# A change to a kernel

A Trainium2 kernel in Tile. Each change is traced through the code before it is run; then its result is given, and at the end why.

## The inputs

From the reference program:

~~~python
D_MODEL = 1024
BATCH = 1
SEQ = 256
DEPTH = 2
CHUNK = 64
HEAD_DIM = 64
EPS = 1e-6
ATTN_HEADS = 8
ATTN_WIDTH = ATTN_HEADS * HEAD_DIM
LEFT_CHUNKS = 8
BAND_CHUNKS = LEFT_CHUNKS + 1
BAND_LEN = BAND_CHUNKS * CHUNK
MAX_REL = 128
REL_TABLE = MAX_REL + CHUNK
SSM_WIDTH = D_MODEL // 4
SSM_GROUP = 16
SSM_GROUPS = SSM_WIDTH // SSM_GROUP
SSM_STATE = 64
DT_MIN = 1e-3
DT_MAX = 1e-1
RET_HEADS = 4
RET_WIDTH = RET_HEADS * HEAD_DIM
ROPE_BASE = 10000.0
MIX_WIDTH = ATTN_WIDTH + SSM_WIDTH + RET_WIDTH
IN_WIDTH = 3 * ATTN_WIDTH + SSM_WIDTH + 4 * RET_WIDTH
N_GROUPS = 4
EXPERTS_PER_GROUP = 8
N_EXPERTS = N_GROUPS * EXPERTS_PER_GROUP
TOP_K = 2
EXPERT_FF = 256
kernel_name = "hybrid_streaming_encoder_hmoe"
~~~

The reference program's inputs, by name, type and shape:

~~~text
x: float32 [1, 256, 1024]
c: float32 [1, 1024]
norm1_g: float32 [2, 1024]
norm2_g: float32 [2, 1024]
w_ada: float32 [2, 1024, 6144]
b_ada: float32 [2, 6144]
w_in: float32 [2, 1024, 2816]
attn_rel_bias: float32 [2, 8, 192]
ssm_a_re: float32 [2, 16, 64]
ssm_a_im: float32 [2, 16, 64]
ssm_log_dt: float32 [2, 16]
ssm_b_re: float32 [2, 16, 64, 16]
ssm_b_im: float32 [2, 16, 64, 16]
ssm_c_re: float32 [2, 16, 16, 64]
ssm_c_im: float32 [2, 16, 16, 64]
ssm_d: float32 [2, 256]
ssm_w_glu: float32 [2, 256, 256]
ssm_b_glu: float32 [2, 256]
ret_gn_g: float32 [2, 256]
w_out: float32 [2, 1024, 1024]
moe_w_group: float32 [2, 1024, 4]
moe_b_group: float32 [2, 4]
moe_w_expert: float32 [2, 1024, 32]
moe_b_expert: float32 [2, 32]
moe_w_gate: float32 [2, 32, 1024, 256]
moe_w_up: float32 [2, 32, 1024, 256]
moe_w_down: float32 [2, 32, 256, 1024]
final_g: float32 [1024]
~~~

## The kernel

This version passes the check below. Parts that the changes do not touch are left out, as marked.

~~~python
import collections
import contextlib
import numpy as np
import concourse.bacc as bacc
import concourse.bass as bass
import concourse.tile as tile
from concourse import mybir
from concourse.bass_utils import run_bass_kernel_spmd
F32 = mybir.dt.float32
F32R = mybir.dt.float32r
BF16 = mybir.dt.bfloat16
I32 = mybir.dt.int32
AF = mybir.ActivationFunctionType
ALU = mybir.AluOpType
AX = mybir.AxisListType
L = 2
S = 256
D = 1024
NE = 32
CAP = 64
EPS = 1e-6
# ... lines 22 to 27 stand in the diff
        out[n] = (o, o + w)
        o += w
# ... lines 30 to 39 stand in the diff
    with tc.tile_pool(name="cp", bufs=1) as cp, tc.tile_pool(name="ring", bufs=NW) as ring, \
            tc.tile_pool(name="pp", bufs=2, space=bass.MemoryType.PSUM) as pp:
        cnt = [0]
        def nm(s):
            cnt[0] += 1
# ... lines 45 to 51 stand in the diff
        @contextlib.contextmanager
        def phase(name):
            with tc.tile_pool(name=nm(name), bufs=1, reuse_waits="tile") as a, \
                    tc.tile_pool(name=nm(name), bufs=1, reuse_waits="tile") as b:
                now[:] = name, a, b
                yield
        def sb(shape, tag, dt=F32):
            name, a, b = now
            return (a if tag in FIRST[name] else b).tile(shape, dt, name=nm(tag), tag=tag, bufs=BUFS[name].get(tag, 1))
        def tagged(tag):
            return lambda shape, dt=F32: sb(shape, tag, dt)
        b4, b2, y2, b1_ = (tagged(t) for t in ("b4", "b2", "y2", "b1"))
        def big(dt=F32):
            return sb([128, 2048], "big", dt)
        def early(dt=F32):
            return sb([128, 2048], "early", dt)
        def ps(tag):
            return pp.tile([128, 512], F32, name=nm(tag), tag=tag, bufs=2)
        def wload(src, t=None):
            if t is None:
                t = ring.tile([128, 2048], F32, name=nm("w"), tag="w")
            SP.dma_start(t, src)
            return t
        def dump(name, ap):
            if dbg is not None and name in dbg:
                SP.dma_start(O[name], ap)
        def load_ada(l, g):
            return [wload(I["w_ada"][l, k * 128:(k + 1) * 128, g * 2048:(g + 1) * 2048]) for k in range(8)]
        def load_ada_slot(l, g, k, t=None):
            return wload(I["w_ada"][l, k * 128:(k + 1) * 128, g * 2048:(g + 1) * 2048], t)
        ahead = {}
        def load_win(l, i):
            return ahead.pop((l, i), None) or wload(I["win"][l, i])
        def load_wout(l, j):
            t = ring.tile([128, 2048], F32, name=nm("w"), tag="w")
            SP.dma_start(t.rearrange("p (k n) -> p k n", k=2),
                         I["w_out"][l, j * 256:(j + 1) * 256].rearrange("(k p) n -> p k n", p=128))
# ... lines 89 to 106 stand in the diff
        ada0 = load_ada(0, 0)
        x = cp.tile([128, 2, 1024], F32, name="x")
        A.dma_start(x, I["x"].rearrange("o (t p) d -> p (o t) d", p=128))
        par, prb = {}, {}
        def load_par(l, eng):
            par[l] = sb([128, NPAR], "par")
            eng.dma_start(par[l], I["par"][l])
        def load_prb(l, eng):
            prb[l] = cp.tile([128, NPRB], F32, name=f"prb{l}", tag="prb")
            eng.dma_start(prb[l], I["prb"][l])
        load_prb(0, A)
        def C(n):
            return cst[:, CST[n][0]:CST[n][1]]
        def Pm(l, n):
            if n in PRB:
                return prb[l][:, PRB[n][0]:PRB[n][1]]
            if n in PAR:
                return par[l][:, PAR[n][0]:PAR[n][1]]
            w = (CST[n][1] - CST[n][0]) // L
            return cst[:, CST[n][0] + l * w:CST[n][0] + (l + 1) * w]
        ident = C("ident")
# ... lines 128 to 132 left out
        V.tensor_copy(tri_bf, C("tri"))
        th = cp.tile([128, 8], F32, name="cth")
        A.activation(th, C("c"), AF.Tanh, scale=0.5)
        c1 = cp.tile([128, 8], F32, name="cc1")
        V.scalar_tensor_tensor(c1, th, 1.0, C("c"), op0=ALU.add, op1=ALU.mult)
        V.tensor_scalar(c1, c1, 0.5, None, op0=ALU.mult)
        modT = [cp.tile([128, 48], F32, name=f"modT{l}") for l in range(L)]
        def ada_mm(acc, k, w):
            for t in range(4):
                PE.matmul(acc[32 * t:32 * t + 32, :], c1[:, k:k + 1].to_broadcast([128, 32]), w[:, t * 512:(t + 1) * 512],
                          start=(k == 0), stop=(k == 7), tile_position=(0, 32 * t))
        def ada(l, g, wt):
            acc = ps("ac")
# ... lines 146 to 149 left out
        def ada_slot(l, j):
            g, k = 1 + j // 8, j % 8
            if k == 0:
                ada_acc[l, g] = ps("ac")
            acc = ada_acc[l, g]
            w = ahead.pop((l, "ada", j), None) or load_ada_slot(l, g, k)
# ... lines 156 to 158 left out
        def ada_row(acc):
            row = y2([128, 512])
            A.activation(row, acc, AF.Copy)
            return row
        def ada_finish(l, g, row):
            tp = ps("tr")
            for f in range(4):
                PE.transpose(tp[:, f * 128:(f + 1) * 128], row[:, f * 128:(f + 1) * 128], ident)
            V.tensor_tensor(modT[l][:, g * 16:(g + 1) * 16].rearrange("p (t f) -> p t f", t=4),
                            tp.rearrange("p (f t r) -> p t f r", f=4, t=4)[:, :, :, 0],
                            Pm(l, "bada")[:, g * 16:(g + 1) * 16].rearrange("p (t f) -> p t f", t=4), op=ALU.add)
        def mod(l, i):
            return modT[l][:, i * 8:(i + 1) * 8]
        def gate_row(l, i, dst, h):
            p = ps("tr")
            for f in range(4):
                col = modT[l][:, i * 8 + h * 4 + f:i * 8 + h * 4 + f + 1]
                PE.matmul(p[:, f * 128:(f + 1) * 128], col.to_broadcast([128, 128]), ident, start=True, stop=True)
            A.activation(dst[:, h * 512:(h + 1) * 512], p, AF.Copy)
        def rsqrt(v, w, tag):
            y = sb([128, w], tag + "y")
            G.tensor_tensor(y, v, mhalf[:, :w], op=ALU.pow)
            t = sb([128, w], tag + "t")
            V.tensor_tensor(t, y, y, op=ALU.mult)
# ... lines 183 to 199 stand in the diff
            MAGIC = 12582912.0
            V.tensor_scalar(dst, src, scale, MAGIC, op0=ALU.mult, op1=ALU.add)
            V.tensor_scalar(dst, dst, -MAGIC, None, op0=ALU.add)
        LN2H, LN2L = 0.693359375, -2.12194440e-4
        COEF = [1.0 / 5040, 1.0 / 720, 1.0 / 120, 1.0 / 24, 1.0 / 6, 0.5, 1.0]
        def expm1(src, w, tag):
            xx = sb([128, w], tag + "x")
            V.tensor_scalar(xx, src, -87.3, 88.0, op0=ALU.max, op1=ALU.min)
# ... lines 208 to 233 left out
        C2 = float(np.float32(TWO_PI - 6.28125).view(np.uint32) & np.uint32(0xFFFFF000))
        C2 = float(np.uint32(np.float32(TWO_PI - 6.28125).view(np.uint32) & np.uint32(0xFFFFF000)).view(np.float32))
        C3 = float(np.float32(TWO_PI - C1 - C2))
        PI = 3.1415925
        def mod2pi(dst, src, n):
            round_(n, src, 1.0 / TWO_PI)
            V.scalar_tensor_tensor(dst, n, -C1, src, op0=ALU.mult, op1=ALU.add)
            V.scalar_tensor_tensor(dst, n, -C2, dst, op0=ALU.mult, op1=ALU.add)
            V.scalar_tensor_tensor(dst, n, -C3, dst, op0=ALU.mult, op1=ALU.add)
            V.tensor_scalar(dst, dst, PI, -PI, op0=ALU.min, op1=ALU.max)
        def sincos(sn, cs, ang, half, neg=False):
            A.activation(sn, ang, AF.Sin, scale=(-1.0 if neg else 1.0))
            A.activation(half, ang, AF.Sin, scale=0.5)
# ... lines 247 to 255 left out
        def s5_prep():
            ldt = C("ldt")
            _, dt = expm1(ldt, 16, "e1")
            live = sb([128, 16], "live")
# ... lines 260 to 262 left out
            V.tensor_tensor(zr, C("are"), dt, op=ALU.mult)
# ... lines 264 to 271 left out
            cs = sb([128, 16], "pcs")
# ... lines 273 to 279 left out
            m2 = sb([128, 16], "m2")
            t = sb([128, 16], "m2t")
            V.tensor_tensor(m2, C("are"), C("are"), op=ALU.mult)
# ... lines 283 to 286 left out
            V.tensor_tensor(t, nr, C("are"), op=ALU.mult)
# ... lines 288 to 290 left out
            V.tensor_tensor(t, ni, C("are"), op=ALU.mult)
# ... lines 292 to 297 left out
            t16 = C("t16")[:, None, :].to_broadcast([128, 16, 16])
# ... lines 299 to 305 left out
        def s5_layer_prep(l):
# ... lines 307 to 311 left out
            for q in range(2):
                b1 = b1_([128, 8, 32])
                b2 = b1_([128, 8, 32])
# ... lines 315 to 318 left out
                p = ps("tr")
# ... lines 320 to 329 left out
        def s5(l, prep, uT, yT):
            E_, z_, end = {}, {}, {}
            def tables(st):
# ... lines 333 to 339 left out
                gs = crs_s[:, q, :].unsqueeze(2).to_broadcast([128, 16, 16])
# ... lines 341 to 348 left out
            def inner(st0):
                bus = [ps("sc").rearrange("p (h s) -> p h s", h=2) for _ in range(2)]
                for c in range(2):
                    for i, bu in enumerate(bus):
                        o, h = 32 * ((st0 + i) % 4), st0 // 4
                        PE.matmul(bu[:, c], prep[0][c][o:o + 32, h, :], uT[o:o + 32, h, :], start=True, stop=True,
                                  tile_position=(o, 0))
                for i, bu in enumerate(bus):
                    scan(st0 + i, bu)
            def scan(st, bu):
                q = l * 8 + st
                E = E_.pop(st)
                m1 = b2([128, 2, 256])
                m2 = b2([128, 2, 256])
# ... lines 363 to 375 left out
            def outer(st):
# ... lines 377 to 380 left out
                dst = end["y"][o:o + 32, st // 4, :]
# ... lines 382 to 414 left out
        def attention(l, qT, kT, v, bias, yT):
            bv = bias.rearrange("p (h k) -> p h k", h=8)
            s_, p_, o_ = {}, {}, {}
            def scores(hp):
                scs = [ps("sc") for _ in range(2)]
                for a, b, q0, k1 in ((0, 256, 128, 256), (256, 384, 0, 128)):
                    for j, sc in enumerate(scs):
                        o = slice(64 * j, 64 * j + 64)
                        PE.matmul(sc[:, a:b], qT[o, hp, q0:q0 + 128], kT[o, hp, 0:k1], start=True, stop=True,
                                  tile_position=(64 * j, 0))
# ... lines 425 to 439 left out
            def turn(h):
                s = s_.pop(h)
                tp = ps("tr")
# ... lines 443 to 447 left out
            def mix(h):
                hp, o = h // 2, 64 * (h % 2)
                if h % 2 == 0:
                    o_[hp] = ps("ac")
                op, pT = o_[hp], p_.pop(h)
                hc = slice(h * 64, h * 64 + 64)
                PE.matmul(op[o:o + 64, 0:256], v[:, 0, hc], pT[:, 0:256], start=True, stop=False,
                          tile_position=(0, o), skip_group_check=True)
                PE.matmul(op[o:o + 64, 128:256], v[:, 1, hc], pT[:, 256:384], start=False, stop=True,
                          tile_position=(0, o), skip_group_check=True)
# ... lines 458 to 461 left out
        def retention(l, qkr, vgr, yT):
            cos = C("cos").rearrange("p (t f) -> p t f", t=2)
            sin = C("sin").rearrange("p (t f) -> p t f", t=2)
# ... lines 465 to 483 left out
            def turn(t):
                af = T_.pop(("a", t)).rearrange("p h f -> p (h f)")
                tp = ps("tr")
# ... lines 487 to 491 left out
            def scores(c):
                scs = [ps("sc") for _ in range(2)]
                kTr, qTr = T_["k"], T_["q"]
                for a, b, k0, q0 in ((0, 256, 0, 0), (256, 384, 128, 128)):
                    for j, sc in enumerate(scs):
                        o = slice(64 * j, 64 * j + 64)
                        PE.matmul(sc[:, a:b], kTr[o, c, k0:k0 + 128], qTr[o, c, q0:256], start=True, stop=True,
                                  tile_position=(64 * j, 0))
# ... lines 500 to 503 left out
                yp = ps("tr")
# ... lines 505 to 527 left out
            def out(t):
                tg = T_.pop(("g", t))
                tp = ps("tr")
# ... lines 531 to 551 left out
        def product(a, get_w, ks, turned, evac, step, banks=None, last=True):
# ... lines 553 to 555 left out
            def half(i, t):
                k = ks[i]
                first, end = banks is None and i == 0, last and i == n - 1
# ... lines 559 to 587 left out
        def mixing(l, pre, xn):
# ... lines 589 to 591 left out
            def run(g):
                for f, args in todo.pop(g, ()):
                    f(*args)
            with tc.manual_schedule(engines={mybir.EngineType.PE}):
# ... lines 596 to 613 left out
                    p = ps("tr").rearrange("p (c s) -> p c s", c=2)
# ... lines 615 to 675 left out
                def attend():
                    bias = wload(I["bias"][l])
# ... lines 678 to 690 left out
                for b, (turned, evac) in enumerate(((False, to_token(qkr)), (False, to_token(vgr)), (True, to_q), (True, to_k),
                                                    (False, to_token(v)))):
                    product(h2, get_win(b), range(8), turned, evac, lambda i: run(8 * b + i))
                for g in sorted(todo):
                    run(g)
# ... lines 696 to 698 left out
                gr1 = b4([128, 1024])
                gr2 = cp.tile([128, 1024], F32, name=nm("gr2"), tag="gr2")
# ... lines 701 to 706 left out
                fill += [(gate_row, (l, i, d, h)) for i, d in ((2, gr1), (5, gr2)) for h in range(2)]
# ... lines 708 to 715 left out
                def to_x(h):
                    hs = slice(h * 512, (h + 1) * 512)
                    def evac(t, p):
                        tmp = y2([128, 512])
                        V.tensor_tensor(tmp, p, gr1[:, hs], op=ALU.mult)
                        V.tensor_tensor(x[:, t, hs], x[:, t, hs], tmp, op=ALU.add)
# ... lines 722 to 726 left out
            return gr2
        a2s, rbs = {}, {}
        def route_prep(l):
            wr = Pm(l, "wr").rearrange("p (k n) -> p k n", k=8)
            sh2 = mod(l, 3)
            a2 = a2s[l] = cp.tile([128, 8], F32, name=nm("a2"), tag="a2")
            V.scalar_tensor_tensor(a2, mod(l, 4), 1.0, Pm(l, "g2n"), op0=ALU.add, op1=ALU.mult)
            p = ps("tr")
            for k in range(8):
                o = 64 * (k % 2)
                PE.matmul(p[o:o + 64, 0:1], wr[:, k, :], sh2[:, k:k + 1], start=(k < 2), stop=(k >= 6), tile_position=(0, o))
            lc = cp.tile([128, 1], F32, name=nm("lc"), tag="lc")
            A.activation(lc, p[:, 0:1], AF.Copy)
            V.tensor_tensor(wr, wr, a2.unsqueeze(2).to_broadcast([128, 8, 64]), op=ALU.mult)
# ... lines 741 to 752 stand in the diff
                for t in range(2):
# ... lines 754 to 775 stand in the diff
            def first_max(src, n, w, desc, tag):
                m = sb([128, n], tag + "m")
                V.tensor_reduce(m, src, axis=AX.X, op=ALU.max)
                eq = sb([128, n, w], tag + "e")
                V.tensor_tensor(eq, src, m.unsqueeze(2).to_broadcast([128, n, w]), op=ALU.is_equal)
                V.tensor_tensor(eq, eq, desc[:, None, :].to_broadcast([128, n, w]), op=ALU.mult)
                f = sb([128, n], tag + "f")
                V.tensor_reduce(f, eq, axis=AX.X, op=ALU.max)
                oh = sb([128, n, w], tag + "o")
                V.tensor_tensor(oh, eq, f.unsqueeze(2).to_broadcast([128, n, w]), op=ALU.is_equal)
# ... lines 786 to 805 stand in the diff
            PE.matmul(pq[:, 32:64], tri_bf, mb[:, 1], start=False, stop=True)
            posm = sb([128, 2, 32], "posm")
            V.tensor_tensor(posm, pq[:, 0:64].rearrange("p (t e) -> p t e", t=2), mb, op=ALU.mult)
            cmi = sb([128, 1], "cmi", dt=I32)
            comb = sb([128, 2, 32], "comb")
            filler(2)
            def weights():
                pc = ps("ac")
                PE.matmul(pc[:, 0:32], ones_bf, mb[:, 0], start=True, stop=False)
                PE.matmul(pc[:, 0:32], ones_bf, mb[:, 1], start=False, stop=True)
# ... lines 816 to 843 stand in the diff
                D_ = Dm[blk] = b4([128, 2, 512], F32R)
                for t in range(2):
                    V.tensor_tensor(D_[:, t].rearrange("p (e s) -> p e s", e=8),
                                    C("iota")[:, None, :].to_broadcast([128, 8, CAP]),
                                    posm[:, t, es].unsqueeze(2).to_broadcast([128, 8, CAP]), op=ALU.is_equal)
# ... lines 849 to 855 stand in the diff
                    h = b2([128, 512])
                    if c % 2:
                        A.activation(h, p, AF.Identity, bias=sh2[:, c:c + 1], scale=a2[:, c:c + 1])
                    else:
                        V.tensor_scalar(h, p, a2[:, c:c + 1], sh2[:, c:c + 1], op0=ALU.mult, op1=ALU.add)
                    hg[blk, c] = h
            def slots(pr):
                blk, po, e0 = pr // 4, pr % 4 * 128, pr * 2
                Dc = b1_([128, 2, 128])
                for t in range(2):
                    G.tensor_tensor(Dc[:, t].rearrange("p (e s) -> p e s", e=2),
                                    Dm[blk][:, t, po:po + 128].bitcast(F32).rearrange("p (e s) -> p e s", e=2),
                                    comb[:, t, e0:e0 + 2].unsqueeze(2).to_broadcast([128, 2, CAP]), op=ALU.mult)
                tp = ps("tr")
                for t in range(2):
                    PE.transpose(tp[:, t * 128:(t + 1) * 128], Dc[:, t], ident)
                cw = sb([128, 1], "cw")
                V.tensor_reduce(cw, tp[:, 0:256], axis=AX.X, op=ALU.add)
                sT = b1_([128, 256], F32R)
                V.tensor_scalar(sT, tp[:, 0:256], 0.0, None, op0=ALU.is_gt)
                return cw, sT
            def gate_up(pr, cw):
# ... lines 878 to 896 stand in the diff
                act = b1_([128, 256])
                V.scalar_tensor_tensor(act, gu[:, 256:512], cw, si, op0=ALU.mult, op1=ALU.mult)
                return act
            def turned(act):
                tq = ps("tr")
                for f in range(2):
                    PE.transpose(tq[:, f * 128:(f + 1) * 128], act[:, f * 128:(f + 1) * 128], ident)
                aT = b1_([128, 256])
                A.activation(aT, tq[:, 0:256], AF.Copy)
                return aT
# ... lines 907 to 924 stand in the diff
                    y = y2([128, 512])
                    V.tensor_tensor(y, yp[h], gr2[:, h * 512:(h + 1) * 512], op=ALU.mult)
                    if whole:
                        out.append((y, None))
                        continue
                    yh = y2([128, 512], F32R)
                    yl = y2([128, 512], F32R)
                    A.activation(yh, y, AF.Copy)
                    V.tensor_tensor(yl, y, yh.bitcast(F32), op=ALU.subtract)
                    out.append((yh, yl))
                return out
            def scatter(sT, ys, whole=False):
# ... lines 937 to 943 stand in the diff
                        else:
                            PE.matmul(p, to, yh, start=True, stop=False)
                            PE.matmul(p, to, yl, start=False, stop=True)
                        V.tensor_tensor(x[:, t, hs], x[:, t, hs], p, op=ALU.add)
            if not ahead:
                for pr in prs:
                    if pr % 4 == 0:
                        gather(pr // 4)
                    cw, sT = slots(pr)
# ... lines 953 to 980 stand in the diff
                    ada_mm(acc, k, w)
                    if k == 7:
                        ada_finish(l + 1, 0, ada_row(acc))
                del nxt[:n]
            sh2, a2 = mod(l, 3), a2s[l]
            with tc.manual_schedule(engines={mybir.EngineType.PE}):
                posm, comb, cmi, r, weights = route(l, filler)
            xhi = big(F32R).rearrange("p (t d) -> p t d", t=2)
            xlo = big(F32R).rearrange("p (t d) -> p t d", t=2)
            for t in range(2):
                for h in range(2):
                    hs = slice(h * 512, (h + 1) * 512)
                    if t and h:
                        G.tensor_scalar(xhi[:, t, hs], x[:, t, hs], r[:, t:t + 1], None, op0=ALU.mult)
                    else:
# ... lines 996 to 1014 stand in the diff
            for j in range(6):
                ahead[n, "ada", j] = load_ada_slot(n, 1, j)
            ahead[n, 0] = load_win(n, 0)
        with phase("prep"):
            s5_prep()
        for l in range(depth):
            more = l + 1 < depth
            with phase("mix"):
                if l == 0:
                    xn0 = rms_x()
                    ada(l, 0, ada0)
                gr2 = mixing(l, lambda: s5_layer_prep(l), xn0 if l == 0 else None)
            with phase("moe"):
                moe(l, gr2, more)
            if more:
                load_prb(l + 1, SP)
        with phase("fin"):
# ... lines 1032 to 1038 stand in the diff
                    V.scalar_tensor_tensor(o[:, t, hs], x[:, t, hs], r[:, t:t + 1], fg[:, hs], op0=ALU.mult, op1=ALU.mult)
                    SP.dma_start(O["out"].rearrange("o (t p) d -> p (o t) d", p=128)[:, t, hs], o[:, t, hs])
def _constants():
    f = np.float32
    p = np.arange(128)
    inv = f(10000.0) ** (-np.arange(32, dtype=f) / f(32))
    ang = (np.arange(S, dtype=f)[:, None] * inv[None, :]).astype(f)
    cos = np.cos(ang).astype(f).reshape(2, 128, 32).transpose(1, 0, 2).reshape(128, 64)
    sin = np.sin(ang).astype(f).reshape(2, 128, 32).transpose(1, 0, 2).reshape(128, 64)
    lg = np.log1p(-np.exp2(-5.0 - np.arange(4, dtype=np.float64)))
    dec = np.zeros((128, 4, 384), f)
    for col0, jo, io, n in ((0, 0, 0, 256), (256, 128, 128, 128)):
        diff = (io + np.arange(n))[None, :] - (jo + p)[:, None]
        for h in range(4):
            dec[:, h, col0:col0 + n] = np.where(diff >= 0, np.exp(lg[h] * np.maximum(diff, 0)) * 0.125, 0.0)
# ... lines 1054 to 1063 stand in the diff
def prepare(inp):
    f = np.float32
    inp = {k: np.asarray(v) for k, v in inp.items()}
    def col(a, n):
        return a.reshape(n, 128).T
    def states(a):
        return a.reshape(L, 8, 2, 64).transpose(2, 3, 0, 1).reshape(128, 16)
    cst = np.zeros((128, NCST), f)
    vals, dec = _constants()
    vals["c"] = col(inp["c"][0], 8)
    vals["are"] = states(inp["ssm_a_re"])
    vals["aim"] = states(inp["ssm_a_im"])
    vals["ldt"] = states(np.broadcast_to(inp["ssm_log_dt"][:, :, None], (L, 16, 64)))
    vals["g1n"] = col(inp["norm1_g"], 16)
    vals["g2n"] = col(inp["norm2_g"], 16)
    vals["bada"] = col(inp["b_ada"], 96)
    for n, (a, b) in CST.items():
        cst[:, a:b] = vals[n]
# ... lines 1082 to 1091 stand in the diff
            a = inp[src][l].transpose(perm).reshape(8, 2, 64, 16)
            z = np.zeros((2, 64, 8, 2, 16), f)
            for j in range(2):
                z[j, :, :, j, :] = a[:, j].transpose(1, 0, 2)
            v[n] = z.reshape(128, 256)
        for n, (a, b) in PAR.items():
            par[l][:, a:b] = v[n]
        for n, (a, b) in PRB.items():
            prb[l][:, a:b] = v[n]
    w = inp["w_in"]
    win = np.empty((L, 11, 128, 2048), f)
    def cols(l, a, b):
        return w[l][:, a:b].reshape(8, 128, b - a).transpose(1, 0, 2)
    for l in range(L):
        win[l, 0] = cols(l, 1536, 1792).reshape(128, 2048)
        for j, a in enumerate((1792, 2304, 0, 512, 1024)):
            c = cols(l, a, a + 512)
            for i in range(2):
                win[l, 1 + 2 * j + i] = c[:, 4 * i:4 * i + 4].reshape(128, 2048)
    rb = inp["attn_rel_bias"]
    q = np.arange(128)[:, None]
    k = np.arange(128)[None, :]
    off = np.clip(k - 128 - q, -128, 63) + 128
    dia = np.clip(k - q, -128, 63) + 128
    bias = np.stack([rb[:, :, off], rb[:, :, dia]], axis=2)
    bias = np.ascontiguousarray(bias.transpose(0, 3, 1, 2, 4)).reshape(L, 128, 2048)
    wgu = np.empty((L, NE, 2, 128, 4, 512), f)
    for n, o in (("moe_w_gate", 0), ("moe_w_up", 256)):
        wgu[..., o:o + 256] = inp[n].reshape(L, NE, 2, 4, 128, 256).transpose(0, 1, 2, 4, 3, 5)
    return {"x": inp["x"], "cst": cst, "par": par, "prb": prb, "decay": dec, "w_ada": inp["w_ada"], "win": win, "bias": bias,
            "w_out": inp["w_out"], "wgu": wgu.reshape(L, NE, 2, 128, 2048), "moe_w_down": inp["moe_w_down"],
            "final_g": inp["final_g"]}
def kernel(**inputs):
    arrays = prepare(inputs)
    nc = bacc.Bacc("TRN2", target_bir_lowering=False, num_devices=1)
    I = {}
    feed = {}
    for n, a in arrays.items():
        a = np.ascontiguousarray(a)
        feed[f"in_{n}_dram"] = a
        I[n] = nc.dram_tensor(f"in_{n}_dram", a.shape, mybir.dt.from_np(a.dtype), kind="ExternalInput").ap()
    O = {"out": nc.dram_tensor("out_0_dram", (1, S, D), F32, kind="ExternalOutput").ap()}
    with tile.TileContext(nc) as tc:
        body(tc, I, O)
    r = run_bass_kernel_spmd(nc, [feed], core_ids=[0])
    return r.results[0]["out_0_dram"]
~~~

## The check

Each version is built for the chip and then run in the instruction-level simulator with its race detector on. The run must end, and the outputs must be finite and agree with the reference within bounds. A version can fail by a data race, a semaphore race, a deadlock, NaN or inf, wrong values, a read of memory that it has not written, or a refusal by the build. The simulator fills memory that was never written with NaN and refuses most reads of bytes that still belong to an earlier tile. Tile gives a tile its slot at its first write; tiles of one tag take their slots in the order in which the code first writes them, while other ready work may be reordered; a deadlock over slots is found when the kernel is built.

## Change 1, to the kernel above

~~~diff
--- before.py
+++ after.py
@@ -22,6 +22,7 @@
 PRIO = 200
 NW = 5
 NW2 = 8
+NW3 = 1
 def _cols(spec):
     out, o = {}, 0
     for n, w in spec:
@@ -30,10 +31,10 @@
     return out, o
 PAR, NPAR = _cols([("bglu", 2), ("dskip", 2), ("gng", 2), ("bre", 256), ("bim", 256), ("cre", 256), ("cim", 256),
                    ("wglu", 512)])
-PRB, NPRB = _cols([("rb", 36), ("wr", 512)])
+PRB, NPRB = _cols([("rb", 40), ("wr", 512)])
 CST, NCST = _cols([("c", 8), ("g1n", 16), ("g2n", 16), ("bada", 96), ("are", 16), ("aim", 16), ("ldt", 16),
-                   ("ident", 128), ("tri", 128), ("iota", 64), ("d4", 4), ("d8", 8), ("cos", 64), ("sin", 64),
-                   ("t16", 16), ("fold", 36)])
+                   ("ident", 128), ("tri", 128), ("iota", 64), ("d8", 8), ("cos", 64), ("sin", 64),
+                   ("t16", 16), ("fold", 40)])
 def body(tc, I, O, dbg=None, depth=L):
     nc = tc.nc
     V, G, A, PE, SP = nc.vector, nc.gpsimd, nc.scalar, nc.tensor, nc.sync
@@ -45,7 +46,7 @@
             return f"{s}_{cnt[0]}"
         BUFS = {"mix": {"early": 3, "b2": 12, "bT": 2, "r4": 2, "big": 2, "b4": 4, "y2": 9, "b1": 8, "wh": 5,
                         "mx": 4, "smx": 4},
-                "moe": {"ring2": NW2, "big": 4, "b4": 2, "b2": 8, "y2": 6, "b1": 10, "cw": 3},
+                "moe": {"ring2": NW2, "ring3": NW3, "big": 2, "b4": 2, "b2": 9, "y2": 6, "b1": 10, "cw": 3},
                 "prep": {"b1": 4}, "fin": {"big": 1, "b4": 1}}
         FIRST = {"mix": {"early", "par", "b2", "bT", "uT", "r4"}, "moe": {"ring2"}, "prep": set(), "fin": set()}
         now = [None, None, None]
@@ -89,18 +90,28 @@
             return t
         turn = [0]
         def wslot():
+            i = turn[0] % (NW + NW2 + NW3)
             turn[0] += 1
-            if turn[0] * NW2 // (NW + NW2) != (turn[0] - 1) * NW2 // (NW + NW2):
+            if i < NW2:
                 return sb([128, 2048], "ring2")
-            return ring.tile([128, 2048], F32, name=nm("w"), tag="w")
-        def load_gu(l, e, i, eng=SP, alloc=None):
-            t = alloc() if alloc else wslot()
-            eng.dma_start(t, I["wgu"][l, e, i])
+            if i < NW2 + NW:
+                return ring.tile([128, 2048], F32, name=nm("w"), tag="w")
+            return sb([128, 2048], "ring3")
+        def load_gu(l, e, i):
+            t = wslot()
+            SP.dma_start(t, I["wgu"][l, e, i])
+            return t.rearrange("p (k n) -> p k n", k=4)
+        def load_wd(l, e):
+            t = wslot()
+            SP.dma_start(t.rearrange("p (k n) -> p k n", k=2), I["moe_w_down"][l, e].rearrange("(k p) n -> p k n", p=128))
+            return t.rearrange("p (c n) -> p c n", c=4)
+        def part_gu(l, e, k):
+            t = b2([128, 512])
+            A.dma_start(t, I["wgu"][l, e, k // 4][:, k % 4 * 512:(k % 4 + 1) * 512])
             return t
-        def load_wd(l, e, eng=SP, alloc=None):
-            t = alloc() if alloc else wslot()
-            eng.dma_start(t.rearrange("p (k n) -> p k n", k=2),
-                          I["moe_w_down"][l, e].rearrange("(k p) n -> p k n", p=128))
+        def part_wd(l, e, f, h):
+            t = b2([128, 512])
+            A.dma_start(t, I["moe_w_down"][l, e, f * 128:(f + 1) * 128, h * 512:(h + 1) * 512])
             return t
         cst = cp.tile([128, NCST], F32, name="cst")
         A.dma_start(cst, I["cst"])
@@ -183,17 +194,17 @@
             V.scalar_tensor_tensor(t, t, -0.5, v, op0=ALU.mult, op1=ALU.mult)
             V.scalar_tensor_tensor(y, t, 1.5, y, op0=ALU.add, op1=ALU.mult)
             return y
-        def rms_scale(scr, halves=((0, 0), (0, 1), (1, 0), (1, 1))):
+        def rms_scale(scr):
             ss = sb([128, 2, 2], "ss")
-            for h, t in halves:
-                hs = slice(h * 512, (h + 1) * 512)
-                A.activation(scr[:, t, hs], x[:, t, hs], AF.Square, accum_out=ss[:, t, h:h + 1])
+            for h in range(2):
+                for t in range(2):
+                    A.activation(scr, x[:, t, h * 512:(h + 1) * 512], AF.Square, accum_out=ss[:, t, h:h + 1])
             v = sb([128, 2], "ssv")
             V.tensor_tensor(v, ss[:, :, 0], ss[:, :, 1], op=ALU.add)
             V.tensor_scalar(v, v, 1.0 / D, EPS, op0=ALU.mult, op1=ALU.add)
             return rsqrt(v, 2, "rr")
         def rms(dst):
-            r = rms_scale(dst)
+            r = rms_scale(dst[:, 0, 0:512])
             V.tensor_scalar(dst[:, 0], x[:, 0], r[:, 0:1], None, op0=ALU.mult)
             A.activation(dst[:, 1], x[:, 1], AF.Copy, scale=r[:, 1:2])
         def round_(dst, src, scale):
@@ -741,12 +752,12 @@
             rbs[l] = lc
         def route_bias(l):
             p = ps("tr")
-            PE.matmul(p[:, 0:36], rbs[l].to_broadcast([128, 128]), C("fold"), start=True, stop=True)
-            V.tensor_tensor(Pm(l, "rb"), Pm(l, "rb"), p[:, 0:36], op=ALU.add)
+            PE.matmul(p[:, 0:40], rbs[l].to_broadcast([128, 128]), C("fold"), start=True, stop=True)
+            V.tensor_tensor(Pm(l, "rb"), Pm(l, "rb"), p[:, 0:40], op=ALU.add)
         def route(l, filler):
             wr = Pm(l, "wr").rearrange("p (k n) -> p k n", k=8)
-            xT = big().rearrange("p (c s) -> p c s", c=8)
-            r = rms_scale(big().rearrange("p (t d) -> p t d", t=2))
+            xT = [b2([128, 2, 256]) for _ in range(4)]
+            r = rms_scale(y2([128, 512]))
             pl = ps("sc")
             for c in range(0, 8, 2):
                 p = ps("tr").rearrange("p (c s) -> p c s", c=2)
@@ -754,22 +765,22 @@
                     for j in range(2):
                         PE.transpose(p[:, j, t * 128:(t + 1) * 128], x[:, t, (c + j) * 128:(c + j + 1) * 128], ident)
                 if c % 4:
-                    V.tensor_copy(xT[:, c:c + 2], p)
+                    V.tensor_copy(xT[c // 2], p)
                 else:
-                    A.activation(xT[:, c:c + 2], p, AF.Copy)
+                    A.activation(xT[c // 2], p, AF.Copy)
                 if c == 2:
                     filler(1)
             for k in range(8):
                 o = 64 * (k % 2)
-                PE.matmul(pl[o:o + 64, 0:256], wr[:, k, :], xT[:, k], start=(k < 2), stop=(k >= 6), tile_position=(0, o))
+                PE.matmul(pl[o:o + 64, 0:256], wr[:, k, :], xT[k // 2][:, k % 2], start=(k < 2), stop=(k >= 6), tile_position=(0, o))
             lt = b1_([128, 256])
             A.activation(lt, pl[:, 0:256], AF.Copy)
             tp = ps("tr")
             for t in range(2):
-                PE.matmul(tp[:, t * 36:(t + 1) * 36], lt[:, t * 128:(t + 1) * 128], C("fold"), start=True, stop=True)
-            lg = sb([128, 2, 36], "lg")
+                PE.matmul(tp[:, t * 40:(t + 1) * 40], lt[:, t * 128:(t + 1) * 128], C("fold"), start=True, stop=True)
+            lg = sb([128, 2, 40], "lg")
             for t in range(2):
-                V.scalar_tensor_tensor(lg[:, t], tp[:, t * 36:(t + 1) * 36], r[:, t:t + 1], Pm(l, "rb"),
+                V.scalar_tensor_tensor(lg[:, t], tp[:, t * 40:(t + 1) * 40], r[:, t:t + 1], Pm(l, "rb"),
                                        op0=ALU.mult, op1=ALU.add)
             dump(f"lg{l}", lg)
             filler(5)
@@ -786,20 +797,18 @@
                 return m, oh
             def flat(a):
                 return a.rearrange("p n e -> p (n e)")
-            ev = sb([128, 8, 8], "ev")
-            V.tensor_copy(ev.rearrange("p (t g) e -> p t (g e)", t=2), lg[:, :, 4:36])
-            m1, oh1 = first_max(ev, 8, 8, C("d8"), "a")
-            ev2 = sb([128, 8, 8], "ev2")
+            ev = lg.rearrange("p t (g e) -> p (t g) e", e=8)
+            m1, oh1 = first_max(ev, 10, 8, C("d8"), "a")
+            ev2 = sb([128, 10, 8], "ev2")
             V.scalar_tensor_tensor(flat(ev2), flat(oh1), -1e30, flat(ev), op0=ALU.mult, op1=ALU.add)
-            m2, oh2 = first_max(ev2, 8, 8, C("d8"), "b")
-            gl = lg[:, :, 0:4]
-            gm, oh4 = first_max(gl, 2, 4, C("d4"), "g")
-            o4 = oh4.rearrange("p t g -> p (t g)").unsqueeze(2).to_broadcast([128, 8, 8])
-            mask = sb([128, 8, 8], "mask")
-            V.tensor_tensor(mask, oh1, oh2, op=ALU.add)
+            m2, oh2 = first_max(ev2, 10, 8, C("d8"), "b")
+            def experts_of(a, w):
+                return a.rearrange("p (t g) e -> p t g e", t=2)[:, :, 0:4, 0:w]
+            o4 = oh1.rearrange("p (t g) e -> p t g e", t=2)[:, :, 4, 0:4].unsqueeze(3).to_broadcast([128, 2, 4, 8])
+            mask = sb([128, 10, 8], "mask")
+            V.tensor_tensor(flat(mask), flat(oh1), flat(oh2), op=ALU.add)
             mb = sb([128, 2, 32], "mb", dt=BF16)
-            mb3 = mb.rearrange("p t (g e) -> p (t g) e", g=4)
-            V.tensor_tensor(mb3, mask, o4, op=ALU.mult)
+            V.tensor_tensor(mb.rearrange("p t (g e) -> p t g e", g=4), experts_of(mask, 8), o4, op=ALU.mult)
             pq = ps("tr")
             PE.matmul(pq[:, 0:32], tri_bf, mb[:, 0], start=True, stop=True)
             PE.matmul(pq[:, 32:64], ones_bf, mb[:, 0], start=True, stop=False)
@@ -816,28 +825,29 @@
                 cm = sb([128, 1], "cm")
                 V.tensor_reduce(cm, pc[:, 0:32], axis=AX.X, op=ALU.max)
                 V.tensor_copy(cmi, cm)
+                m5 = m1.rearrange("p (t g) -> p t g", t=2)
                 ge = sb([128, 2, 4], "ge")
-                V.tensor_tensor(ge, gl, gm.unsqueeze(2).to_broadcast([128, 2, 4]), op=ALU.subtract)
-                e = sb([128, 2, 4], "ee")
+                V.tensor_tensor(ge, lg[:, :, 32:36], m5[:, :, 4:5].to_broadcast([128, 2, 4]), op=ALU.subtract)
+                e = sb([128, 2, 5], "ee")
                 V.tensor_tensor(e.rearrange("p t g -> p (t g)"), m2, m1, op=ALU.subtract)
                 A.activation(ge, ge, AF.Exp)
                 A.activation(e, e, AF.Exp)
                 gs = sb([128, 2], "gs")
                 V.tensor_reduce(gs, ge, axis=AX.X, op=ALU.add)
-                w1 = sb([128, 2, 4], "w1")
+                w1 = sb([128, 2, 5], "w1")
                 V.tensor_scalar(w1, e, 1.0, None, op0=ALU.add)
-                V.tensor_tensor(w1, w1, gs.unsqueeze(2).to_broadcast([128, 2, 4]), op=ALU.mult)
+                V.tensor_tensor(w1, w1, gs.unsqueeze(2).to_broadcast([128, 2, 5]), op=ALU.mult)
                 V.reciprocal(w1, w1)
-                w2 = sb([128, 2, 4], "w2")
+                w2 = sb([128, 2, 5], "w2")
                 V.tensor_tensor(w2, w1, e, op=ALU.mult)
-                c3 = comb.rearrange("p t (g e) -> p (t g) e", g=4)
-                for oh, w in ((oh1, w1), (oh2, w2)):
-                    V.tensor_tensor(oh, oh, w.rearrange("p t g -> p (t g)").unsqueeze(2).to_broadcast([128, 8, 8]),
+                wa, both = sb([128, 10, 8], "wa"), sb([128, 10, 8], "both")
+                for o, oh, w in ((wa, oh1, w1), (both, oh2, w2)):
+                    V.tensor_tensor(o, oh, w.rearrange("p t g -> p (t g)").unsqueeze(2).to_broadcast([128, 10, 8]),
                                     op=ALU.mult)
-                V.tensor_tensor(oh1, oh1, oh2, op=ALU.add)
-                V.tensor_tensor(c3, oh1, o4, op=ALU.mult)
+                V.tensor_tensor(flat(both), flat(both), flat(wa), op=ALU.add)
+                V.tensor_tensor(comb.rearrange("p t (g e) -> p t g e", g=4), experts_of(both, 8), o4, op=ALU.mult)
             return posm, comb, cmi, r, weights
-        def experts(posm, comb, xhi, xlo, a2, sh2, gr2, get_gu, get_wd, prs, ahead=True, after=None):
+        def experts(posm, comb, xhi, xlo, a2, sh2, gr2, l, prs, ahead=True, after=None, between=None):
             hg, Dm = {}, {}
             def gather(blk):
                 es = slice(blk * 8, blk * 8 + 8)
@@ -849,7 +859,7 @@
                 if blk == 0 and after:
                     after()
                 for c in range(8):
-                    p = ps("tr")
+                    p = ps(("tr", "ac")[c // 2 % 2])
                     cs = slice(c * 128, (c + 1) * 128)
                     for i, (a, t) in enumerate(((xhi, 0), (xhi, 1), (xlo, 0), (xlo, 1))):
                         PE.matmul(p, a[:, t, cs], D_[:, t], start=(i == 0), stop=(i == 3))
@@ -878,19 +888,16 @@
                 blk, po, e0 = pr // 4, pr % 4 * 128, pr * 2
                 gu = ps("mm")
                 w = {}
+                order = [(k, j) for j in range(2) for k in range(8)]
                 if ahead:
                     for i in range(2):
                         for j in range(2):
-                            w[j, i] = get_gu(e0 + j, i)
-                    order = [(k, j) for k in range(8) for j in range(2)]
-                else:
-                    order = [(k, j) for j in range(2) for k in range(8)]
+                            w[j, i] = load_gu(l, e0 + j, i)
+                    order.sort()
                 for k, j in order:
-                    if (j, k // 4) not in w:
-                        w[j, k // 4] = get_gu(e0 + j, k // 4)
                     o = 64 * j
                     PE.matmul(gu[o:o + 64, :], hg[blk, k][:, po + o:po + o + 64],
-                              w[j, k // 4].rearrange("p (k n) -> p k n", k=4)[:, k % 4, :],
+                              w[j, k // 4][:, k % 4] if ahead else part_gu(l, e0 + j, k),
                               start=(k == 0), stop=(k == 7), tile_position=(0, o))
                 si = b1_([128, 256])
                 A.activation(si, gu[:, 0:256], AF.Silu)
@@ -907,18 +914,14 @@
             def down(pr, aT, whole=False):
                 e0 = pr * 2
                 yp = [ps("sc") for _ in range(2)]
-                wd = [None, None]
+                order = [(h, f, j) for j in range(2) for h in range(2) for f in range(2)]
                 if ahead:
-                    wd = [get_wd(e0 + j) for j in range(2)]
-                    order = [(h, f, j) for h in range(2) for f in range(2) for j in range(2)]
-                else:
-                    order = [(h, f, j) for j in range(2) for h in range(2) for f in range(2)]
+                    wd = [load_wd(l, e0 + j) for j in range(2)]
+                    order.sort()
                 for h, f, j in order:
-                    if wd[j] is None:
-                        wd[j] = get_wd(e0 + j)
                     o = 64 * j
                     PE.matmul(yp[h][o:o + 64, :], aT[:, f * 128 + o:f * 128 + o + 64],
-                              wd[j][:, f * 1024 + h * 512:f * 1024 + (h + 1) * 512],
+                              wd[j][:, 2 * f + h] if ahead else part_wd(l, e0 + j, f, h),
                               start=(f == 0), stop=(f == 1), tile_position=(0, o))
                 out = []
                 for h in range(2):
@@ -937,7 +940,7 @@
                 for h, (yh, yl) in enumerate(ys):
                     hs = slice(h * 512, (h + 1) * 512)
                     for t in range(2):
-                        p = ps("ac")
+                        p = ps(("ac", "tr")[h])
                         to = sT[:, t * 128:(t + 1) * 128]
                         if whole:
                             PE.matmul(p, to.bitcast(F32), yh, start=True, stop=True)
@@ -953,28 +956,32 @@
                     scatter(sT, down(pr, turned(gate_up(pr, cw))))
                 return
             sTs, ys, aT = {}, {}, {}
-            final = prs[-1] == 15
             def front(pr):
                 cw, sTs[pr] = slots(pr)
                 return gate_up(pr, cw)
-            with tc.manual_schedule(engines={mybir.EngineType.PE}):
-                for i, pr in enumerate(prs):
-                    first, end = pr % 4 == 0, pr == 15
-                    if first:
-                        gather(pr // 4)
-                    elif not end:
-                        act = front(pr)
-                    if i >= 2:
-                        scatter(sTs[pr - 2], ys[pr - 2])
-                    if i >= 1:
-                        ys[pr - 1] = down(pr - 1, aT[pr - 1])
-                    if first or end:
-                        act = front(pr)
-                    aT[pr] = turned(act)
-                scatter(sTs[pr - 1], ys[pr - 1])
-                scatter(sTs[pr], down(pr, aT[pr], final), final)
+            def run(prs):
+                with tc.manual_schedule(engines={mybir.EngineType.PE}):
+                    for pr in prs:
+                        if pr % 4 == 0:
+                            gather(pr // 4)
+                        if pr < 15:
+                            act = front(pr)
+                        if pr >= 2:
+                            scatter(sTs[pr - 2], ys[pr - 2])
+                        if pr >= 1:
+                            ys[pr - 1] = down(pr - 1, aT[pr - 1])
+                        if pr == 15:
+                            act = front(pr)
+                        aT[pr] = turned(act)
+                    if pr == 15:
+                        scatter(sTs[14], ys[14])
+                        scatter(sTs[15], down(15, aT[15], True), True)
+            run(prs[:8])
+            between()
+            run(prs[8:])
         def moe(l, gr2, more):
-            nxt = [(k, load_ada_slot(l + 1, 0, k, sb([128, 2048], "ring2"))) for k in range(8)] if more else []
+            turn[0] = 0
+            nxt = [(k, load_ada_slot(l + 1, 0, k, wslot())) for k in range(8)] if more else []
             acc = ps("ac") if more else None
             def filler(n):
                 for k, w in nxt[:n]:
@@ -996,19 +1003,15 @@
                         A.activation(xhi[:, t, hs], x[:, t, hs], AF.Copy, scale=r[:, t:t + 1])
                     V.scalar_tensor_tensor(xlo[:, t, hs], x[:, t, hs], r[:, t:t + 1], xhi[:, t, hs].bitcast(F32),
                                            op0=ALU.mult, op1=ALU.subtract)
-            main = lambda prs: experts(posm, comb, xhi, xlo, a2, sh2, gr2, lambda e, i: load_gu(l, e, i),
-                                       lambda e: load_wd(l, e), prs, after=weights)
-            main(range(0, 8))
-            n = nc.values_load(cmi[0:1, 0:1], min_val=0, max_val=S)
-            with tc.If(n > CAP):
-                posr = sb([128, 2, 32], "posr")
-                V.tensor_copy(posr, posm)
-                with tc.For_i(0, S // CAP - 1, 1):
-                    V.tensor_scalar(posr, posr, -float(CAP), None, op0=ALU.add)
-                    experts(posr, comb, xhi, xlo, a2, sh2, gr2,
-                            lambda e, i: load_gu(l, e, i, eng=A, alloc=big),
-                            lambda e: load_wd(l, e, eng=A, alloc=big), range(16), ahead=False)
-            main(range(8, 16))
+            def overflow():
+                n = nc.values_load(cmi[0:1, 0:1], min_val=0, max_val=S)
+                with tc.If(n > CAP):
+                    posr = sb([128, 2, 32], "posr")
+                    V.tensor_copy(posr, posm)
+                    with tc.For_i(0, S // CAP - 1, 1):
+                        V.tensor_scalar(posr, posr, -float(CAP), None, op0=ALU.add)
+                        experts(posr, comb, xhi, xlo, a2, sh2, gr2, l, range(16), ahead=False)
+            experts(posm, comb, xhi, xlo, a2, sh2, gr2, l, range(16), after=weights, between=overflow)
             if more:
                 fetch(l + 1)
         def fetch(n):
@@ -1032,7 +1035,7 @@
             fg = b4([128, 1024])
             A.dma_start(fg, bass.AP(tensor=I["final_g"].tensor, offset=0, ap=[[0, 128], [1, 1024]]))
             o = big().rearrange("p (t d) -> p t d", t=2)
-            r = rms_scale(o)
+            r = rms_scale(o[:, 0, 0:512])
             for h in range(2):
                 hs = slice(h * 512, (h + 1) * 512)
                 for t in range(2):
@@ -1054,10 +1057,9 @@
     out = {
         "ident": np.eye(128, dtype=f), "tri": (p[:, None] <= p[None, :]).astype(f),
         "iota": np.broadcast_to(np.arange(1, CAP + 1, dtype=f), (128, CAP)),
-        "d4": np.broadcast_to(np.arange(4, 0, -1).astype(f), (128, 4)),
         "d8": np.broadcast_to(np.arange(8, 0, -1).astype(f), (128, 8)),
         "cos": cos, "sin": sin,
-        "fold": (p[:, None] % 64 == np.arange(36)[None, :]).astype(f),
+        "fold": (p[:, None] % 64 == np.arange(40)[None, :]).astype(f),
         "t16": np.broadcast_to(np.arange(16, dtype=f), (128, 16)),
     }
     return out, dec.reshape(128, -1)
@@ -1082,10 +1084,10 @@
     par = np.zeros((L, 128, NPAR), f)
     prb = np.zeros((L, 128, NPRB), f)
     for l in range(L):
-        wr = np.concatenate([inp["moe_w_group"][l], inp["moe_w_expert"][l], np.zeros((D, 28), f)], axis=1)
-        rb = np.concatenate([inp["moe_b_group"][l], inp["moe_b_expert"][l]])
+        wr = np.concatenate([inp["moe_w_expert"][l], inp["moe_w_group"][l], np.zeros((D, 28), f)], axis=1)
+        rb = np.concatenate([inp["moe_b_expert"][l], inp["moe_b_group"][l], np.full(4, -1e30, f)])
         v = {"bglu": col(inp["ssm_b_glu"][l], 2), "dskip": col(inp["ssm_d"][l], 2), "gng": col(inp["ret_gn_g"][l], 2),
-             "rb": np.broadcast_to(rb, (128, 36)), "wr": wr.reshape(8, 128, 64).transpose(1, 0, 2).reshape(128, 512),
+             "rb": np.broadcast_to(rb, (128, 40)), "wr": wr.reshape(8, 128, 64).transpose(1, 0, 2).reshape(128, 512),
              "wglu": inp["ssm_w_glu"][l].reshape(2, 128, 256).transpose(1, 0, 2).reshape(128, 512)}
         for n, src, perm in (("bre", "ssm_b_re", (0, 1, 2)), ("bim", "ssm_b_im", (0, 1, 2)),
                              ("cre", "ssm_c_re", (0, 2, 1)), ("cim", "ssm_c_im", (0, 2, 1))):
~~~

### Trace

1. The diff in its order.
   - Constants: `NW3 = 1`; `rb` and `fold` go from 36 to 40 columns; `d4` goes.
   - `BUFS["moe"]`: `ring3` 1 is new, `big` 4 to 2, `b2` 8 to 9; `y2` stays 6, `b1` 10, `cw` 3.
   - `wslot` cycles 8 `ring2`, 5 `w`, 1 `ring3`. `load_gu`/`load_wd` return 3-D views. `part_gu`/`part_wd` load [128, 512] pieces into `b2` on the scalar queue.
   - `rms_scale` squares four times into one [128, 512] scratch.
   - `route`: `xT` becomes four `b2` tiles, the scratch a `y2` tile; 40 columns per token tile, the groups a fifth row of eight.
   - `weights`: shapes 5 and 10, new `wa` and `both`.
   - `gather` alternates PSUM tags `tr`/`ac`, `scatter` uses `ac`/`tr`.
   - `experts` has `run(prs[:8])`, `between()`, `run(prs[8:])`; `overflow` is called between. `moe` resets `turn` and takes `nxt` through `wslot`.
   - Host: expert columns before group columns, four pads of -1e30.

2. Does the routing layout still agree? `wr` has 32 + 4 + 28 = 64 columns, and `fold` picks rows 0 to 39 of both halves. Columns 36 to 39 get zero weight plus -1e30. `lg` is [128, 2, 40], so `ev` is [128, 10, 8] with rows 4 and 9 for the groups. `o4` takes row 4, entries 0:4, of `oh1`. `d8` gives the first maximum. The pads never win: second maxima come from real groups, since the winner drops by 1e30 and three real logits remain above. `e` for row 4 is finite, `gs` is at least 1, so `reciprocal` is finite. Values hold.

3. Is `oh1` overwritten before `o4` is read in `weights`? The products go to `wa` and `both`, and `oh1` is only read. `both` is written by the second loop trip before `flat(both)` is read. Every operand is SBUF on the vector engine.

4. Space: per partition `big` loses 16 KiB, `ring3` adds 8 KiB, `b2` adds 2 KiB, the router tiles well under 2 KiB. The moe pools shrink, so no sum is needed.

5. `wslot`: with `more`, `nxt` takes i = 0 to 7, all `ring2`; then pair 0 takes four `w` tiles for gate/up, and later loads continue at i = 12 (`w`), 13 (`ring3`), 0 (`ring2`). The eight `nxt` tiles are consumed by `filler(1)`, `filler(5)`, `filler(2)`, 8 in all, before any gather. Without `more` the first four come from `ring2`. The queue order matches consumption order, so nothing here blocks.

6. PSUM tags `ac`, `tr`, `sc`, `mm` at two bufs make eight banks. `acc` of the filler ends with k == 7 inside `route`, before `gather` asks for `ac`. Each `gather` and `scatter` bank is evacuated by one vector or scalar instruction, and the two-buf rotation goes on. Matmul starts and stops are per group, whole bank, or column tiles at 0 and 64 (0, 32, 64 and 96 in `ada_mm`), which are different quadrants.

7. Does the `b2` tag suffice in the overflow? `gather` leaves eight `hg` tiles live for four pairs; `part_gu` needs a ninth, which exists. Slots come from a free pool, so each of the 24 pieces of a pair, 16 of `part_gu` and 8 of `part_wd`, can reuse that ninth slot after its matmul. `hg[1]` of the main path has its last reader in `front(7)`, inside the first `run`. Tight, but it closes. In `route`, four `xT` tiles are freed by the eight logit matmuls.

8. What stays live over `between()`? Last trip of `run(prs[:8])`, pr = 7: `front(7)`, `scatter(sTs[5], ys[5])`, `ys[6] = down(6, aT[6])`, `aT[7] = turned(act)`. The final scatters stand under `if pr == 15`, which is false. So after this run `sTs[6]`, `sTs[7]`, `aT[7]` and `ys[6]` remain for the second run: pr = 8 issues `scatter(sTs[6], ys[6])` and `down(7, aT[7])`. The earlier version finished both scatters at the end of each `main`.

9. Count `b1` (10 bufs): three held. An overflow pair needs `Dc`, `sT`, `si`, `act`, `aT`, at most five. 8 of 10, fine. `cw` of pair 7 was last read by its own `act` instruction; fine too.

10. Count `y2` (6 bufs). `down(6)` has `whole=False`, so each half made `yh` and `yl` and appended both: `ys[6]` holds 2 x 2 = 4 slots. Two slots are free when the overflow body starts. Its first `down` (also `whole=False`) writes `y = y2([128, 512])`, the fifth slot; `yh`, written by `A.activation(yh, y, AF.Copy)`, the sixth. Then `yl` needs a slot at `V.tensor_tensor(yl, y, yh.bitcast(F32), op=ALU.subtract)`. This instruction reads both `y` and `yh`, so neither can be released before it, and its own first write waits for a seventh slot.

11. Can a slot of `ys[6]` be freed earlier by reordering? Its readers are the matmuls of `scatter(sTs[6], ys[6])`, traced after the `tc.If`. The body of an If is scheduled as a unit. On the manually ordered PE queue that scatter follows `gather(2)` and `front(8)`, and `gather(2)` needs `Dm[2]` of tag `b4`, first written after the overflow's `b4` tiles in code order. So the scatter cannot move ahead of the If, and the overflow's `yl` can never get its slot.

12. Does it depend on the data? No: `with tc.If(n > CAP)` and `tc.For_i` are traced and allocated whichever way the branch goes at run time. Without an overflow in the drawn inputs the body must still be built. Within the normal path the peak is 5: `scatter(pr - 2)` frees four slots before `down(pr - 1)` takes y, yh, yl, then y, yh, yl with the first `y` freed. Five of six fits there, but with four held the overflow would need nine.

13. Weighing: routing values, `b2`, `b1`, PSUM and weight rings hold. The `y2` cycle is certain on every schedule and arises at slot allocation. The forecast is that the build finds a deadlock: `yl` in the overflow's first `down` waits for a slot held by `ys[6]`, whose reader stands behind the If.

Verdict before the run: it deadlocks (chance of passing: 4 in 100).

### Result

The version deadlocked.

~~~text
DeadlockException: Deadlock detected!
Tile b1_666_2870 (needed by I-2795, BassTileConditionalBlock from kernel.py::1008) is waiting for a slot of tag 'b1' of pool 'moe_361' (bufs=10); only 3 of that tag's slots are held (by b1_597_2616, b1_624_2702, b1_647_2778), but this control-flow block can't start until as many are free as its body uses.
Tile w_1515_5247 (needed by I-5248, InstDMACopy from kernel.py::102) is waiting for a slot of tag 'w' of pool 'ring' (bufs=5); all of that tag's slots are held by w_1459_5071, w_1498_5203, w_1499_5205, w_1513_5243, w_1514_5245.
Tile ring3_1516_5249 (needed by I-5250, InstDMACopy from kernel.py::102) is waiting for a slot of tag 'ring3' of pool 'moe_361' (bufs=1); all of that tag's slots are held by ring3_1460_5073.
Tile ring2_1525_5289 (needed by I-5290, InstDMACopy from kernel.py::106) is waiting for a slot of tag 'ring2' of pool 'moe_360' (bufs=8); all of that tag's slots are held by ring2_1461_5075, ring2_1462_5077, ring2_1471_5117, ring2_1472_5119, ring2_1486_5157, ring2_1487_5159, ring2_1488_5161, ring2_1489_5163.
If the tiles on a line above must be live at the same time, raise bufs= for their tag or give some of them another tag.
  line 1136, in kernel: with tile.TileContext(nc) as tc:
~~~

## Trying a fix

Tile b1_666_2870 is wanted by I-2795, the conditional block. Of ten `b1` slots three are held: b1_597_2616, b1_624_2702 and b1_647_2778, by count `sTs[6]`, `sTs[7]` and `aT[7]`. Their readers, `scatter(sTs[6], ys[6])`, `down(7, aT[7])` and the scatter of pair 7, come after `between()`. The block starts only with as many slots free as its body uses, so seven do not suffice; step 9 counted simple liveness. The w, ring3 and ring2 lines show second-run loads queued behind it. `if pr == 15:` set this off by withholding the drain at pair 7. `ys[6]` also holds four of six `y2` slots. A repair must see to both tags, and releasing both before the block does so; more `b1` bufs alone leaves `y2`. Draining each run cures both without more space.

~~~diff
--- before.py
+++ after.py
@@ -967,14 +967,13 @@
                         if pr < 15:
                             act = front(pr)
-                        if pr >= 2:
+                        if pr - prs[0] >= 2:
                             scatter(sTs[pr - 2], ys[pr - 2])
-                        if pr >= 1:
+                        if pr - prs[0] >= 1:
                             ys[pr - 1] = down(pr - 1, aT[pr - 1])
                         if pr == 15:
                             act = front(pr)
                         aT[pr] = turned(act)
-                    if pr == 15:
-                        scatter(sTs[14], ys[14])
-                        scatter(sTs[15], down(15, aT[15], True), True)
+                    scatter(sTs[pr - 1], ys[pr - 1])
+                    scatter(sTs[pr], down(pr, aT[pr], pr == 15), pr == 15)
             run(prs[:8])
             between()
~~~

Each run now scatters its last two pairs, and the second run starts its pipeline afresh at pair 8, so no pair is missed or repeated. No `b1`, `y2`, `b2`, `b4` or `cw` tile of the first run has a reader after the block. No tile is added. The remaining risk is the body's `b2` demand of eight `hg` tiles plus a piece, exactly nine, or a value or race fault that the deadlock hid. Chance of passing: 85 in 100.

The patched version passed the check.

The run confirms that draining both tags at the end of each run removes the deadlock, and no hidden fault showed; the patched version was not run on a chip. It cures the fault. It gives up the overlap of the last two scatters and `down(7, aT[7])` with pair 8. It also frees `y2`, though no run tried that tag alone. That `y2` would block follows from the code: two slots are free, and `y`, `yh` and `yl` of one half must be live together in the body.

## Why change 1 failed

The deciding rule comes from the message: a control-flow block starts only when as many slots of a tag are free as its body uses. The readers that would free the held slots are traced behind `between()`, and on the manually ordered PE queue they follow `gather(2)`, whose `b4` tile is first written after the overflow's, so the block waits for them and they wait for the block.

Before the change each `main` call ended with the scatters of its last two pairs, so no `b1` or `y2` tile crossed the `tc.If`.

On a chip. The build stops while the instructions are being ordered, so no program exists and nothing reaches a chip.

The trace in hindsight. The mechanism was right: step 8 found the tiles carried over the block, and step 11 found readers behind the If. The tag blamed was not the reported one.

Step 9, "8 of 10, fine", is false. Its count of three held tiles is correct, but it added a peak of five live tiles; by the message's rule the block needs more than the seven free slots before it starts.

Step 10 counts the two free `y2` slots rightly, but it lets the body start and wait inside at `yl`. The body never starts, so that wait, and the end of step 11 that rests on it, are not what happened. Step 13 falls with it: "`yl` in the overflow's first `down` waits" is not the reported wait, and its list of tags that hold wrongly includes `b1`.

The count of four `y2` slots held by `ys[6]` is right. The message lists no `y2` wait, but by the same rule the two free slots are too few for a body that uses at least three; this was not run by itself. The patched version holds no `ys` across the block.

To carry over. When a software pipeline is carried across a `tc.If`, list every tile live over the block whose reader comes later. Compare the free slots of each tag with the number of that tag's slots that the body uses, which can be more than its peak of live tiles.
